# A change to a kernel

A Trainium2 kernel in Tile for eight cores. Each change is traced through the code before it is run; then its result is given, and at the end why.

## The reference

~~~python
import jax, jax.numpy as jnp
from jax import lax
import numpy as np
D_MODEL = 1024
BATCH = 1
SEQ = 128
DEPTH = 1
DEC_BATCH = 1
DEC_SEQ = 512
PAST_LEN = 128
GRID_W = 64
HEAD_DIM = 64
ATTN_DIM = D_MODEL // 2
N_HEADS = ATTN_DIM // HEAD_DIM
N_KV = 2
KV_GROUP = N_HEADS // N_KV
KV_DIM = N_KV * HEAD_DIM
CONV_DIM = D_MODEL - ATTN_DIM
CONV_WIDTH = 3
D_FF = -(-(8 * D_MODEL) // (3 * 256)) * 256
IN_DIM = ATTN_DIM + 2 * KV_DIM + 3 * CONV_DIM
ROT_PAIRS = HEAD_DIM // 4
ROPE_THETA = 10000.0
Q_BLOCK = 128
RMS_EPS = 1e-6
kernel_name = "hymba_diffusion_prefix_step"
def _rms(x, g):
    xf = x.astype(jnp.float32)
    y = xf * lax.rsqrt(jnp.mean(xf * xf, axis=-1, keepdims=True) + RMS_EPS)
    return (y * g.astype(jnp.float32)).astype(x.dtype)
def _axial_rope_tables(n_tokens, dtype):
    rows = n_tokens // GRID_W
    row = jnp.repeat(jnp.arange(rows, dtype=jnp.float32), GRID_W)
    col = jnp.tile(jnp.arange(GRID_W, dtype=jnp.float32), rows)
    inv = 1.0 / (ROPE_THETA ** (jnp.arange(ROT_PAIRS, dtype=jnp.float32) / ROT_PAIRS))
    ang = jnp.stack([row[:, None] * inv, col[:, None] * inv], axis=1)
    return jnp.cos(ang).astype(dtype), jnp.sin(ang).astype(dtype)
def _apply_rope(x, cos, sin):
    b, s, h, _ = x.shape
    xr = x.reshape(b, s, h, 2, 2, ROT_PAIRS)
    x1, x2 = xr[..., 0, :], xr[..., 1, :]
    c = cos[None, :, None]
    sn = sin[None, :, None]
    out = jnp.stack([x1 * c - x2 * sn, x1 * sn + x2 * c], axis=-2)
    return out.reshape(b, s, h, HEAD_DIM)
def _block_attention(q, k, v):
    b, s = q.shape[:2]
    nb = s // Q_BLOCK
    qb = q.reshape(b, nb, Q_BLOCK, N_KV, KV_GROUP, HEAD_DIM).transpose(1, 0, 2, 3, 4, 5)
    scale = HEAD_DIM ** -0.5
    def one_block(qblk):
        sc = jnp.einsum("bqkgd,btkd->bkgqt", qblk, k).astype(jnp.float32) * scale
        p = jax.nn.softmax(sc, axis=-1).astype(v.dtype)
        return jnp.einsum("bkgqt,btkd->bqkgd", p, v)
    out = lax.map(one_block, qb)
    return out.transpose(1, 0, 2, 3, 4, 5).reshape(b, s, ATTN_DIM)
def _short_conv(u, w):
    up = jnp.pad(u, ((0, 0), (1, 1), (0, 0)))
    return w[0] * up[:, :-2] + w[1] * up[:, 1:-1] + w[2] * up[:, 2:]
def _mixer(h, rope, ctx_k, ctx_v, w_in, q_norm, k_norm, conv_w, attn_out_norm, conv_out_norm, w_out):
    b, s, _ = h.shape
    proj = h @ w_in
    q, k, v, gb, gc, u = jnp.split(
        proj, np.cumsum([ATTN_DIM, KV_DIM, KV_DIM, CONV_DIM, CONV_DIM]).tolist(), axis=-1)
    q = _rms(q.reshape(b, s, N_HEADS, HEAD_DIM), q_norm)
    k = _rms(k.reshape(b, s, N_KV, HEAD_DIM), k_norm)
    v = v.reshape(b, s, N_KV, HEAD_DIM)
    if rope is None:
        attn = _block_attention(q, k, v)
    else:
        cos, sin = rope
        q_r = _apply_rope(q, cos, sin)
        k_r = _apply_rope(k, cos, sin)
        k_all = jnp.concatenate([ctx_k, k_r], axis=1)
        v_all = jnp.concatenate([ctx_v, v], axis=1)
        attn = _block_attention(q_r, k_all, v_all)
    y_conv = gb * _short_conv(gc * u, conv_w)
    merged = jnp.concatenate([_rms(attn, attn_out_norm), _rms(y_conv, conv_out_norm)], axis=-1)
    return merged @ w_out, k, v
def _layer(x, cond, rope, ctx_k, ctx_v, norm_mix, norm_ffn, w_ada, b_ada, w_in, q_norm, k_norm,
           conv_w, attn_out_norm, conv_out_norm, w_out, w_gate_up, w_down):
    mod = (jax.nn.silu(cond) @ w_ada + b_ada)[:, None, :]
    sh1, sc1, g1, sh2, sc2, g2 = jnp.split(mod, 6, axis=-1)
    h = _rms(x, norm_mix) * (1 + sc1) + sh1
    mix, k, v = _mixer(h, rope, ctx_k, ctx_v, w_in, q_norm, k_norm, conv_w,
                       attn_out_norm, conv_out_norm, w_out)
    x = x + g1 * mix
    h2 = _rms(x, norm_ffn) * (1 + sc2) + sh2
    gate, up = jnp.split(h2 @ w_gate_up, 2, axis=-1)
    x = x + g2 * ((jax.nn.silu(gate) * up) @ w_down)
    return x, k, v
def setup_float32(seed: int = 0) -> dict:
    key = jax.random.key(0)
    ks = jax.random.split(key, 20)
    f = jnp.float32
    nrm = lambda k, shape, s: jax.random.normal(k, shape, f) * s
    return {
        "x_prompt": nrm(ks[0], (BATCH, SEQ, D_MODEL), 1.0),
        "x_sample": nrm(ks[1], (DEC_BATCH, DEC_SEQ, D_MODEL), 1.0),
        "c": nrm(ks[2], (DEC_BATCH, D_MODEL), 1.0),
        "cache_k": nrm(ks[3], (DEC_BATCH, DEPTH, PAST_LEN, N_KV, HEAD_DIM), 1.0),
        "cache_v": nrm(ks[4], (DEC_BATCH, DEPTH, PAST_LEN, N_KV, HEAD_DIM), 1.0),
        "c_ctx": nrm(ks[5], (D_MODEL,), 1.0),
        "norm_mix": 1.0 + nrm(ks[6], (DEPTH, D_MODEL), 0.02),
        "norm_ffn": 1.0 + nrm(ks[7], (DEPTH, D_MODEL), 0.02),
        "w_ada": nrm(ks[8], (DEPTH, D_MODEL, 6 * D_MODEL), 0.5 * D_MODEL ** -0.5),
        "b_ada": nrm(ks[9], (DEPTH, 6 * D_MODEL), 0.02),
        "w_in": nrm(ks[10], (DEPTH, D_MODEL, IN_DIM), D_MODEL ** -0.5),
        "q_norm": 1.0 + nrm(ks[11], (DEPTH, HEAD_DIM), 0.02),
        "k_norm": 1.0 + nrm(ks[12], (DEPTH, HEAD_DIM), 0.02),
        "conv_w": nrm(ks[13], (DEPTH, CONV_WIDTH, CONV_DIM), CONV_WIDTH ** -0.5),
        "attn_out_norm": 1.0 + nrm(ks[14], (DEPTH, ATTN_DIM), 0.02),
        "conv_out_norm": 1.0 + nrm(ks[15], (DEPTH, CONV_DIM), 0.02),
        "w_out": nrm(ks[16], (DEPTH, D_MODEL, D_MODEL), D_MODEL ** -0.5),
        "w_gate_up": nrm(ks[17], (DEPTH, D_MODEL, 2 * D_FF), D_MODEL ** -0.5),
        "w_down": nrm(ks[18], (DEPTH, D_FF, D_MODEL), D_FF ** -0.5),
    }
def reference_float32(x_prompt, x_sample, c, cache_k, cache_v, c_ctx, norm_mix, norm_ffn, w_ada, b_ada,
              w_in, q_norm, k_norm, conv_w, attn_out_norm, conv_out_norm, w_out, w_gate_up, w_down):
    rope = _axial_rope_tables(x_sample.shape[1], x_sample.dtype)
    cond_ctx = c_ctx[None, :]
    xp = x_prompt
    xs = x_sample
    new_k, new_v = [], []
    for l in range(DEPTH):
        params = (norm_mix[l], norm_ffn[l], w_ada[l], b_ada[l], w_in[l], q_norm[l], k_norm[l],
                  conv_w[l], attn_out_norm[l], conv_out_norm[l], w_out[l], w_gate_up[l], w_down[l])
        xp, k_l, v_l = _layer(xp, cond_ctx, None, None, None, *params)
        new_k.append(k_l)
        new_v.append(v_l)
        xs, _, _ = _layer(xs, c, rope, cache_k[:, l], cache_v[:, l], *params)
    ctx_k = jnp.stack(new_k, axis=1)
    ctx_v = jnp.stack(new_v, axis=1)
    return (xp, xs, ctx_k, ctx_v)
_drawn_inputs = setup_float32
def setup_float32(seed=0):
    import zlib
    import numpy as np
    out = dict(_drawn_inputs(seed))
    spreads = {}
    factors = {'norm_mix': 2.856,
     'norm_ffn': 8.0,
     'q_norm': 8.0,
     'k_norm': 3.159,
     'attn_out_norm': 8.0,
     'conv_out_norm': 8.0}
    for name, (base, spread) in spreads.items():
        noise = np.random.default_rng([zlib.crc32(name.encode()), seed]).standard_normal(out[name].shape)
        drawn = base * np.exp(spread * noise) if base else spread * noise
        out[name] = __import__('jax').numpy.asarray(drawn.astype(out[name].dtype))
    for name, factor in factors.items():
        out[name] = (out[name] * factor).astype(out[name].dtype)
    return out
def setup_inputs():
    return {k: jnp.asarray(v).astype(jnp.bfloat16) for k, v in setup_float32(0).items()}
def reference(**inputs):
    out = reference_float32(**{k: v.astype(jnp.float32) for k, v in inputs.items()})
    return jax.tree.map(lambda v: v.astype(jnp.bfloat16), out)
~~~

## The kernel

This version passes the check below. Parts that the changes do not touch are left out, as marked.

~~~python
import numpy as np
import ml_dtypes
import concourse.bass as bass
from concourse import mybir
BF = mybir.dt.bfloat16
F32 = mybir.dt.float32
AF = mybir.ActivationFunctionType
OP = mybir.AluOpType
AX = mybir.AxisListType
EPS = 1e-6
R8 = ("core_a", "core_b", "hbm")
def input_shard_spec():
    return {
        "x_prompt": (None, R8, None),
        "c": (None, R8),
        "c_ctx": (R8,),
        "w_ada": (None, R8, None),
        "w_down": (None, R8, None),
        "conv_w": (None, None, R8),
        "cache_k": (None, None, None, "core_a", None),
        "cache_v": (None, None, None, "core_a", None),
    }
def _rope():
    inv = 1.0 / (10000.0 ** (np.arange(16, dtype=np.float32) / np.float32(16)))
    pos = np.arange(512)
    row = (pos // 64).astype(np.float32)
    col = (pos % 64).astype(np.float32)
    ang = np.stack([row[:, None] * inv, col[:, None] * inv], axis=1).astype(np.float32)
    c, s = np.cos(ang), np.sin(ang)
    C = np.stack([c, c], axis=2).reshape(4, 128, 64).transpose(1, 0, 2)
    S = np.stack([-s, s], axis=2).reshape(4, 128, 64).transpose(1, 0, 2)
    return np.ascontiguousarray(np.stack([C, S], axis=1)).reshape(128, 512).astype(np.float32)
ID, BD, ON, SEL = 0, 128, 256, 384
NCONST = SEL + 64
def _consts():
    t = np.zeros((128, NCONST), np.float32)
    t[:, ID:ID + 128] = np.eye(128)
    t[:64, BD:BD + 64] = 1.0 / 512
    t[64:, BD + 64:BD + 128] = 1.0 / 512
    t[:, ON:ON + 128] = 1.0 / 1024
    for g in range(2):
        for p in range(128):
            t[p, SEL + g * 32 + g * 16 + p % 16] = 1.0
    return t.astype(ml_dtypes.bfloat16)
FT = [(0, 128), (128, 128), (256, 96)]
GRP = [(0, 0, 16), (1, 16, 32), (1, 48, 32)]
def kernel(tc, ins, outs):
    nc = tc.nc
    V, A, P, T, SY = nc.vector, nc.scalar, nc.gpsimd, nc.tensor, nc.sync
    d_const = nc.inline_tensor(_consts(), name="cst")
    d_rope = nc.inline_tensor(_rope(), name="ropet")
    with tc.sbuf_pool(name="sb", bufs=1) as sb, tc.psum_pool(name="ps", bufs=1) as pp:
        def t_(shape, name, dt=BF, tag=None):
            return sb.tile(shape, dt, name=name, tag=tag or name)
        def ps(shape, bank, dt=F32):
            return pp.tile(shape, dt, name=f"ps{bank}", tag=f"b{bank}")
        m1a = t_([128, 8, 32], "m1a", F32)
        m2a = t_([128, 8, 64], "m2a", F32)
        mg = [t_([128, 8, w], f"mg{i}") for i, (_, _, w) in enumerate(GRP)]
        h2r = [t_([128, 8, 8, w], f"h2r{i}") for i, (_, _, w) in enumerate(GRP)]
        rv = [t_([128, w // 16, 1024], f"rv{i}") for i, (_, _, w) in enumerate(GRP)]
# ... lines 62 to 64 left out
        with tc.collective(replica_groups=[list(range(8))], shared_outs=[s[:] for s in shared],
                           sems=20) as cc, tc.manual_schedule():
            sems = list(cc.sems)
            def send(dst, src, **kw):
                s = sems.pop(0)
                n = cc.remote_dma_broadcast_einops(dst, src, remote_sem=s, **kw)
                return lambda: cc.wait_inc(s, n, acquire=[dst])
# ... lines 72 to 105 left out
            def loads_0():
                SY.dma_start(out=wqkv[:, :, 0, :], in_=win[:, :, bass.ds(pid * 64, 64)])
                SY.dma_start(out=wqkv[:, :, 1, :], in_=win[:, :, bass.ds(grp * 64 + 512, 64)])
            def loads_0b():
                SY.dma_start(out=wqkv[:, :, 2, :], in_=win[:, :, bass.ds(grp * 64 + 640, 64)])
                for t in range(3):
                    SY.dma_start(out=wc[:, :, t, :], in_=win[:, :, bass.ds(pid * 64 + (768 + 512 * t), 64)])
# ... lines 113 to 129 left out
            def loads_2():
                for t in range(2):
                    SY.dma_start(out=wgu[:, :, t, :], in_=wg_d[:, :, bass.ds(pid * 352 + 2816 * t, 352)])
            def loads_3():
                for f, (o, n) in enumerate(FT):
                    SY.dma_start(out=wd[0:n, f, :], in_=ins["w_down"][0, o:o + n, :])
# ... lines 136 to 140 left out
            ident = cst[:, ID:ID + 128]
            def keep_warm(n, bank):
                pt = ps([128, 512], bank)
                for _ in range(n):
                    T.matmul(pt[:], warm[:, 0:128], warm[:], start=True, stop=True)
            def rsqrt(out, src, tmp, scale=1.0):
                A.activation(tmp, src, AF.Ln, scale=scale, bias=eps[0:src.shape[0], :])
                A.activation(out, tmp, AF.Exp, scale=-0.5)
# ... lines 149 to 161 left out
            def ada_bias():
                pvt = ps([128, 56], 7, BF)
                T.transpose(pvt[:], vec[:], cst[0:56, ID:ID + 56])
                V.tensor_copy(vT[:], pvt[:])
                V.tensor_scalar(b8[:], vT[:, 0:48], 0.125, None, OP.mult)
                for o in (8, 32):
                    V.tensor_scalar(b8[:, o:o + 8], b8[:, o:o + 8], 0.125, None, OP.add)
            def ada_send(c0, n, recv, name, w, bank, gate=None):
                pt = ps([128, n, 4], bank)
                for j in range(n):
                    T.matmul(pt[:, j, :], w[:, j * 128:(j + 1) * 128], cs[:].rearrange("p a b -> p (a b)"), start=True, stop=True)
                if c0 == 0:
                    ada_bias()
                part = t_([128, n, 2], name + "p", F32)
                V.tensor_tensor(part[:], pt[:, :, 0:2], b8[:, c0:c0 + n].unsqueeze(2).to_broadcast([128, n, 2]), OP.add)
                V.tensor_tensor(part[:], pt[:, :, 2:4], part[:], OP.add)
                if gate is not None:
                    V.tensor_copy(gate, part[0:1, 0, 0:1])
                return send(recv[:], part[:].rearrange("p a b -> p (a b)"), repeat="R p c -> S p R c")
            def ada_recv(wait, n, recv, name):
                wait()
                m = t_([128, n, 2], name, F32)
                V.tensor_reduce(m[:].rearrange("p a b -> p (a b)"), recv[:].rearrange("p r c -> p c r"), AX.X, OP.add)
                return m
            loads_0()
            w1 = ada_send(0, 16, m1a, "m1", wa, 6, gate=wqkv[0:1, 0, 2, 0:1])
            loads_0b()
            ssx = t_([80, 1], "ssx", F32)
# ... lines 190 to 194 left out
            rsqrt(rx[:, 0:1], ssx[:], rx[:, 1:2], scale=1.0 / 1024)
            V.tensor_scalar(dgf[:], cst[0:80, ID:ID + 80], rx[:, 0:1], None, OP.mult)
            V.tensor_copy(dg[:, 0, :], dgf[:])
            V.tensor_tensor(dg[:, 1, :], dgf[:], dg[:, 0, :], OP.subtract)
            xtp = [ps([128, 2, 80], (6, 7, 3, 5)[q]) for q in range(4)]
            for k in range(8):
                for t in range(2):
                    T.matmul(xtp[k // 2][:, k % 2, :], xo[:, k * 128:(k + 1) * 128], dg[:, t, :], start=(t == 0), stop=(t == 1))
            xT = t_([128, 8, 80], "xT")
            pt = ps([128, 8, 80], 4, BF)
            for k in range(8):
                T.transpose(pt[:, k, :], xo[:, k * 128:(k + 1) * 128], cst[0:80, ID:ID + 80])
            keep_warm(9, 0)
            m1 = ada_recv(w1, 16, m1a, "m1")
            sh1 = m1[:, 0:8, :]
            a1 = t_([128, 8, 2], "a1", F32)
            V.tensor_tensor(a1[:], m1[:, 8:16, :], nm.unsqueeze(2).to_broadcast([128, 8, 2]), OP.mult)
            hown = t_([128, 8, 80], "hown")
            wx = []
            for q in range(2):
                for b in range(2):
                    for kk in range(2):
                        k = 4 * q + 2 * b + kk
                        src = xtp[2 * q + b][:, kk, :]
                        for c, sl in ((1, slice(16, 80)), (0, slice(0, 16))):
                            if b:
                                A.activation(hown[:, k, sl], src[:, sl], AF.Identity, bias=sh1[:, k, c:c + 1], scale=a1[:, k, c:c + 1])
                            else:
                                V.tensor_scalar(hown[:, k, sl], src[:, sl], a1[:, k, c:c + 1], sh1[:, k, c:c + 1], OP.mult, OP.add)
                wx.append(send(hX[q][:], hown[:, 4 * q:4 * q + 4, :], repeat="R p k t -> S p R k t"))
            V.tensor_copy(rtab[0:1, 0, 0, 0:1], hown[0:1, 7, 0:1])
            loads_1()
# ... lines 227 to 231 left out
            def relayout(k):
                q, kk = k // 4, k % 4
                A.copy(hP[:, k, :].rearrange("p (r u) -> p r u", r=8), hX[q][:, :, kk, 0:16])
                V.tensor_copy(hS[:, k, :].rearrange("p (g r u) -> p r g u", g=2, r=8),
                              hX[q][:, :, kk, 16:80].rearrange("p r (g u) -> p r g u", g=2))
# ... lines 237 to 247 left out
            def half(ap, h):
                r = ap.rearrange("p t (a h i) -> p t a h i", a=2, h=2)
                return r[:, :, :, h, :]
            for h in range(2):
                P.tensor_copy(half(gks[:], h), half(gkf[:], 1 - h))
            CT = t_([128, 4, 2, 64], "CT", F32)
            ST = t_([128, 4, 2, 64], "ST", F32)
# ... lines 255 to 257 left out
            pq = pp.tile([128, 4, 256], F32, name="pq", tag="b12")
            catT = [t_([128, 8, w], f"catT{i}") for i, (_, _, w) in enumerate(GRP)]
            def conv_z(n, gcs, u, name):
                z = t_([128, n + 2], name + "z", F32)
                V.memset(z[64:128, 0:1], 0.0)
                V.memset(z[64:128, n + 1:n + 2], 0.0)
                q = n // 2
                for h in range(2):
                    V.tensor_tensor(z[64:128, 1 + q * h:1 + q * h + q], gcs[64:128, q * h:q * h + q], u[64 * h:64 * h + 64, :], OP.mult)
                y = t_([128, n], name + "y", F32)
                A.activation(y[64:128, :], z[64:128, 1:n + 1], AF.Copy, scale=vT2[64:128, 17:18])
                return z, y
            def conv_y(zy, o, n, gb, dst):
                z, y = zy
                ys = y[64:128, o:o + n]
                V.scalar_tensor_tensor(ys, z[64:128, o:o + n], vT2[64:128, 16:17], ys, OP.mult, OP.add)
                V.scalar_tensor_tensor(ys, z[64:128, o + 2:o + n + 2], vT2[64:128, 18:19], ys, OP.mult, OP.add)
                V.tensor_tensor(dst[64:128], ys.rearrange("p (s u) -> p s u", s=8), gb.rearrange("p (s u) -> p s u", s=8), OP.mult)
# ... lines 276 to 308 left out
            pdum = ps([128, 512], 5)
            def dummy(n):
                for _ in range(n):
                    T.matmul(pdum[:], warm[:, 0:128], warm[:], start=True, stop=True)
# ... lines 313 to 317 left out
            kvo = t_([128, 2, 2, 64], "kvo")
            def rope1(a, sl):
                V.tensor_tensor(tcs[:, a, sl], pqv[:, sl, a, :], CT[:, sl, a, :], OP.mult)
                for h in range(2):
                    V.tensor_tensor(half(tss[:, a, sl], h), half(pqv[:, sl, a, :], 1 - h), half(ST[:, sl, a, :], h), OP.mult)
                V.tensor_tensor(tcs[:, a, sl], tcs[:, a, sl], tss[:, a, sl], OP.add)
            def rope2(a, sl):
                n = sl.stop - sl.start
                V.tensor_tensor(qkr[:, a, sl], tcs[:, a, sl], rr[:, 0, a, sl].unsqueeze(2).to_broadcast([128, n, 64]), OP.mult)
            lo, hi = slice(0, 2), slice(2, 4)
            gcs = t_([128, 512], "csg", F32)
            gps = t_([128, 128], "gps", F32)
            A.activation(sqs[:, :, 1, :], pqv[:, :, 1, :], AF.Square)
            V.tensor_tensor(tcs[:, 1], pqv[:, :, 1, :], CT[:, :, 1, :], OP.mult)
            V.tensor_reduce(ss[:, 1, :], sqs[:, :, 1, :], AX.X, OP.add)
            A.activation(sqs[:, :, 0, :], pqv[:, :, 0, :], AF.Square)
            rsqrt(rr[:, 0, 1], ss[:, 1], rr[:, 1, 1], scale=1.0 / 64)
            for h in range(2):
                V.tensor_tensor(half(tss[:, 1], h), half(pqv[:, :, 1, :], 1 - h), half(ST[:, :, 1, :], h), OP.mult)
            V.tensor_tensor(tcs[:, 1], tcs[:, 1], tss[:, 1], OP.add)
            A.copy(gcs[64:128, :], pcA[64:128, :])
            rope2(1, slice(0, 4))
            for j in range(4):
                T.transpose(pkt[:, j, :], qkr[:, 1, j, :], ident)
            V.tensor_reduce(ss[:, 0, :], sqs[:, :, 0, :], AX.X, OP.add)
            rsqrt(rr[:, 0, 0], ss[:, 0], rr[:, 1, 0], scale=1.0 / 64)
            A.copy(kTa[:, 0:5, :], pkt[:, 0:5, :])
            A.copy(vaug[:, 0:4, 0:64], pqv[:, :, 2, :])
            dummy(4)
            rope1(0, lo)
            rope2(0, lo)
            for j in range(2):
                T.transpose(pqt[:, j, :], qkr[:, 0, j, :], ident)
            A.copy(qTa[:, 0:2, :], pqt[:, 0:2, :])
            dummy(1)
            A.activation(sqp[:, 0:2, :].rearrange("p a b -> p (a b)"), pP[:, 0:128], AF.Square)
            rope1(0, hi)
            rope2(0, hi)
            V.tensor_reduce(ssp[:, 0:2], sqp[:, 0:2], AX.X, OP.add)
            A.copy(gps[64:128, :], pP[64:128, 192:320])
            rsqrt(rrp[:, 0, 0:2], ssp[:, 0:2], rrp[:, 1, 0:2], scale=1.0 / 64)
            sc = ps([128, 4, 128], 5)
            s01 = pp.tile([128, 2, 512], F32, name="s01", tag="b12")
            nmj = t_([128, 4, 2], "nmj", F32)
            nmx = t_([128, 5], "nmx")
            pTj = t_([128, 2, 5, 256], "pTj")
            rec = t_([64, 2, 2, 256], "rec", F32)
            s2 = ps([128, 512], 6)
            s3 = ps([128, 512], 7)
            sj = [s01[:, 0, :], s01[:, 1, :], s2[:], s3[:]]
            def scores(j):
                T.matmul(sj[j], qTa[:, j, :], kTa[:, 0:4, :].rearrange("p a b -> p (a b)"), start=True, stop=True)
                T.matmul(sc[:, j, :], qTa[:, j, :], kTa[:, 4, :], start=True, stop=True, skip_group_check=True)
            def maxes(j):
                V.tensor_reduce(nmj[:, j, 0:1], sj[j], AX.X, OP.max, negate=True)
                V.tensor_reduce(nmj[:, j, 1:2], sc[:, j, :], AX.X, OP.max, negate=True)
                V.tensor_tensor(nmx[:, j:j + 1], nmj[:, j, 0:1], nmj[:, j, 1:2], OP.min)
            def pass2(h, s4, sl, between=None):
                q2 = qTa[:, 2 * h:2 * h + 2, :].rearrange("p a b -> p (a b)")
                for b in (2, 0, 1):
                    ii = range(2 * b, min(2 * b + 2, 5))
                    for i in ii:
                        T.matmul(s4[i], kTa[:, i, :], q2, start=(i % 2 == 0), stop=False, skip_group_check=True)
                    for i in ii:
                        for j in range(2):
                            jj = 2 * h + j
                            T.matmul(s4[i][:, j * 128:(j + 1) * 128], nmx[:, jj:jj + 1].to_broadcast([128, 128]), ident,
                                     start=False, stop=True, skip_group_check=True)
                for q, (ap, i0, n) in enumerate(sl):
                    A.activation(pTj[:, h, i0:i0 + n, :], ap, AF.Exp)
                    if q == 0 and between is not None:
                        between(0, st0b[:, 1, :])
            def values_mm(h, po):
                for i in range(5):
                    T.matmul(po, vaug[:, i, :], pTj[:, h, i, :], start=(i == 0), stop=(i == 4), skip_group_check=True)
            def values_ln(h, po):
                A.activation(rec[:, h, 0, :], po[64:128], AF.Ln)
                A.activation(rec[:, h, 1, :], rec[:, h, 0, :], AF.Exp, scale=-1.0)
            def values_mul(h, po):
                V.tensor_tensor(catT[1 + h][0:64], po[0:64].rearrange("p (s u) -> p s u", s=8),
                                rec[:, h, 1, :].rearrange("p (s u) -> p s u", s=8), OP.mult)
            kvs = t_([128, 2, 64], "kvs", F32)
            scores(0)
            scores(1)
            for j in range(2, 4):
                T.transpose(pqt[:, j, :], qkr[:, 0, j, :], ident)
            for t in (1, 0):
                V.scalar_tensor_tensor(qkp[:, t, :], pP[:, t * 64:t * 64 + 64], rrp[:, 0, t:t + 1], gkf[:, t, :], OP.mult, OP.mult)
            T.transpose(pqv2[:], vec2[:], cst[0:19, ID:ID + 19])
            T.transpose(pkt[:, 5, :], qkp[:, 1, :], ident)
            T.transpose(pqt[:, 4, :], qkp[:, 0, :], ident)
            A.copy(qTa[:, 2:5, :], pqt[:, 2:5, :])
            A.copy(vT2[:], pqv2[:])
            A.copy(kTa[:, 5, :], pkt[:, 5, :])
            gpb = t_([64, 128], "gpb", F32)
            zc = conv_z(512, gcs, pU[:, 0:256], "cs")
            zp = conv_z(128, gps, pU[:, 256:320], "cp")
            maxes(0)
            maxes(1)
            A.copy(vaug[:, 5, 0:64], pP[:, 128:192])
            A.copy(gpb[:], pP[0:64, 192:320])
            A.copy(kvs[:].rearrange("p a b -> p (a b)"), pP[:, 320:448])
            scores(2)
            scores(3)
            pa = ps([128, 4, 128], 0)
            T.matmul(pa[:, 0, :], qTa[:, 4, :], kTa[:, 5, :], start=True, stop=True)
            for _ in range(12):
                T.matmul(pa[:, 3, :], warm[:, 0:128], warm[:, 0:128], start=True, stop=True, skip_group_check=True)
            st0 = pp.tile([128, 2, 512], F32, name="st0", tag="b12")
            st0b = ps([128, 2, 256], 4)
            hv = st0[:].rearrange("p a (b c) -> p (a b) c", b=2)
            pass2(0, [hv[:, i, :] for i in range(4)] + [st0b[:, 0, :]],
                  [(st0b[:, 0, :].unsqueeze(1), 4, 1), (hv[:, 0:2, :], 0, 2), (hv[:, 2:4, :], 2, 2)])
            maxes(2)
            maxes(3)
            w2 = ada_send(16, 32, m2a, "m2", wa2, 5)
            values_mm(0, st0b[:, 1, :])
            values_ln(0, st0b[:, 1, :])
            V.tensor_reduce(nmx[:, 4:5], pa[:, 0, :], AX.X, OP.max, negate=True)
            st1 = [ps([128, 2, 256], b) for b in (6, 7, 5)]
            pass2(1, [st1[i // 2][:, i % 2, :] for i in range(5)],
                  [(st1[2][:, 0:1, :], 4, 1), (st1[0][:], 0, 2), (st1[1][:], 2, 2)])
            conv_y(zc, 0, 256, pcA[0:64, 0:256], catT[1])
            values_mul(0, st0b[:, 1, :])
            wmg = [None] * 3
            wmg[1] = send(mg[1][:], catT[1][:], rearrange="R p S c -> S p R c")
            G2 = t_([128, 2, 1024], "G2", F32)
            xmb = t_([128, 8, 80], "xmb")
            dtile = {}
            def dense(i, out):
                c, o, w = GRP[i]
                m = mg[i]
                pda, pdb = [d[:, 0:5 * w].rearrange("p (n t) -> p n t", n=5) for d in dtile[i]]
                msq = t_([128, 8, w], f"msq{i}")
                A.activation(msq[:], m[:], AF.Square)
                mgg = t_([128, 8, w], f"mgg{i}")
                V.tensor_tensor(mgg[:], m[:], vT2[:, 8:16].unsqueeze(2).to_broadcast([128, 8, w]), OP.mult)
                for r in range(8):
                    T.matmul(pda[:, 4, :], cst[:, BD:BD + 128], msq[:, r, :], start=(r == 0), stop=(r == 7), skip_group_check=True)
                rr = t_([128, 4, w], f"rrd{i}", F32)
                rsqrt(rr[:, 0, :], pda[:, 4, :], rr[:, 1, :])
                mgs = t_([128, 8, w], f"mgs{i}")
                V.tensor_tensor(mgs[:], mgg[:], rr[:, 0, :].unsqueeze(1).to_broadcast([128, 8, w]), OP.mult)
                yield
                xm = t_([128, 8, w], f"xm{i}", F32)
                xsq = t_([128, 8, w], f"xsq{i}")
                xa = t_([128, 8, w], f"xa{i}", F32)
                for n2 in range(2):
                    sl = slice(n2 * 4, n2 * 4 + 4)
                    for n in range(4):
                        nn = n2 * 4 + n
                        for r in range(8):
                            T.matmul((pda, pdb)[n2][:, n, :], wo[:, r, nn * 128:(nn + 1) * 128], mgs[:, r, :], start=(r == 0), stop=(r == 7), skip_group_check=True)
                    yield
                for n2 in range(2):
                    sl = slice(n2 * 4, n2 * 4 + 4)
                    V.tensor_tensor(xm[:, sl, :], (pda, pdb)[n2][:, 0:4, :], m2[:, sl, c:c + 1].to_broadcast([128, 4, w]), OP.mult)
                    V.tensor_tensor(xm[:, sl, :], xm[:, sl, :], xT[:, sl, o:o + w], OP.add)
                    A.activation(xsq[:, sl, :], xm[:, sl, :], AF.Square)
                    V.tensor_tensor(xa[:, sl, :], xm[:, sl, :], a2[:, sl, c:c + 1].to_broadcast([128, 4, w]), OP.mult)
                yield
                for nn in range(8):
                    T.matmul(pdb[:, 4, :], cst[:, ON:ON + 128], xsq[:, nn, :], start=(nn == 0), stop=(nn == 7), skip_group_check=True)
                rsqrt(rr[:, 2, :], pdb[:, 4, :], rr[:, 3, :])
                V.tensor_tensor(xa[:], xa[:], rr[:, 2, :].unsqueeze(1).to_broadcast([128, 8, w]), OP.mult)
                h2 = t_([128, 8, w], f"h2{i}")
                V.tensor_tensor(h2[:], xa[:], m2[:, 8:16, c:c + 1].to_broadcast([128, 8, w]), OP.add)
                A.copy(xmb[:, :, o:o + w], xm[:])
                out.append(send(h2r[i][:], h2[:], repeat="R p k t -> S p R k t"))
                yield
            act = [t_([128, 3, w // 16, 8, 16], f"act{i}") for i, (_, _, w) in enumerate(GRP)]
            gu = {}
            def gate_up(i, f, pg, pu):
                _, _, w = GRP[i]
                fo, fm = FT[f]
                for (pt, t) in ((pg, 0), (pu, 1)):
                    for k in range(8):
                        T.matmul(pt[0:fm, :], wgu[:, k, t, fo:fo + fm], h2r[i][:, :, k, :], start=(k == 0), stop=(k == 7), skip_group_check=True)
            def glu(i, f, pg, pu):
                _, _, w = GRP[i]
                ng = w // 16
                fo, fm = FT[f]
                sg = sb.tile([128, 8 * w], F32, name="sg", tag=f"sg{i}", bufs=2)
                A.activation(sg[0:fm, :], pg[0:fm, :], AF.Silu)
                V.tensor_tensor(act[i][0:fm, f].rearrange("p g r u -> p r g u"),
                                pu[0:fm, :].rearrange("p (r g u) -> p r g u", r=8, g=ng),
                                sg[0:fm, :].rearrange("p (r g u) -> p r g u", r=8, g=ng), OP.mult)
            pdn = [t_([128, w // 16, 1024], f"pd{i}", tag=("pd0", "sh1", "pd2")[i]) for i, (_, _, w) in enumerate(GRP)]
            dring = [0]
            def down(i):
                c, _, w = GRP[i]
                for g in range(w // 16):
                    for n in range(2):
                        pt = ps([128, 512], (3, 4)[dring[0] % 2])
                        dring[0] += 1
                        for f, (fo, fm) in enumerate(FT):
                            T.matmul(pt[:], act[i][0:fm, f, g].rearrange("p r u -> p (r u)"), wd[0:fm, f, n * 512:(n + 1) * 512], start=(f == 0), stop=(f == 2))
                        V.tensor_tensor(pdn[i][:, g, n * 512:(n + 1) * 512], pt[:], G2[:, c, n * 512:(n + 1) * 512], OP.mult)
                return send(rv[i][:], pdn[i][:], rearrange="R (S u) g n -> S (R u) g n")
            gbase = [0, 32, 64]
            def final(i):
                c, o, w = GRP[i]
                ng = w // 16
                fo_t = t_([w, 1024], f"fo{i}")
                for n in range(2):
                    pt = ps([w, 512], (0, 4)[n])
                    for j in range(4):
                        T.matmul(pt[:, j * 128:(j + 1) * 128], xmb[:, n * 4 + j, o:o + w], ident, start=(j == 0), stop=False, skip_group_check=True)
                    for g in range(ng):
                        T.matmul(pt[:], cst[:, SEL + g * 32:SEL + g * 32 + w], rv[i][:, g, n * 512:(n + 1) * 512], start=False, stop=(g == ng - 1), skip_group_check=True)
                    A.copy(fo_t[:, n * 512:(n + 1) * 512], pt[:])
                b = gbase[i]
                return send(gall[b:b + w], fo_t[:], repeat="R p n -> S p R n")
            def store(i, wait):
                wait()
                if i == 0:
                    SY.dma_start(out=outs[0][0].rearrange("(r u) n -> u r n", u=16), in_=gall[0:16])
                else:
                    SY.dma_start(out=outs[1][0].rearrange("(h r v) n -> h v r n", h=2, r=8)[i - 1], in_=gall[32 * i:32 * i + 32])
            def g2rows(ci):
                for n in range(2):
                    pt = ps([128, 512], 6 + n)
                    for j in range(4):
                        T.matmul(pt[:, j * 128:(j + 1) * 128], g2b[:, n * 4 + j, ci:ci + 1].to_broadcast([128, 128]), ident, start=True, stop=True)
                    A.copy(G2[:, ci, n * 512:(n + 1) * 512], pt[:])
            wh = []
            dP, d0, d1 = dense(0, wh), dense(1, wh), dense(2, wh)
            def step(d, n=1):
                for _ in range(n):
                    next(d)
            m2 = ada_recv(w2, 32, m2a, "m2")
            wmg[1]()
            conv_y(zc, 256, 256, pcA[0:64, 256:512], catT[2])
            a2 = t_([128, 8, 2], "a2", F32)
            V.tensor_tensor(a2[:], m2[:, 16:24, :], nf.unsqueeze(2).to_broadcast([128, 8, 2]), OP.mult)
            g2b = t_([128, 8, 2], "g2b")
            V.tensor_copy(g2b[:], m2[:, 24:32, :])
            dtile[1] = [ps([128, 512], 4)[:], ps([128, 512], 3)[:]]
            step(d0)
            T.matmul(pa[:, 1, :], kTa[:, 5, :], qTa[:, 4, :], start=True, stop=False, skip_group_check=True)
            T.matmul(pa[:, 1, :], nmx[:, 4:5].to_broadcast([128, 128]), ident, start=False, stop=True, skip_group_check=True)
            pTp = t_([128, 128], "pTp")
            A.activation(pTp[:], pa[:, 1, :], AF.Exp)
            values_mm(1, st1[2][:, 1, :])
            values_ln(1, st1[2][:, 1, :])
            T.matmul(pa[:, 2, :], vaug[:, 5, :], pTp[:], start=True, stop=True, skip_group_check=True)
            recp = t_([64, 2, 128], "recp", F32)
            A.activation(recp[:, 0, :], pa[64:128, 2, :], AF.Ln)
            A.activation(recp[:, 1, :], recp[:, 0, :], AF.Exp, scale=-1.0)
            step(d0)
            step(d0)
            values_mul(1, st1[2][:, 1, :])
            wmg[2] = send(mg[2][:], catT[2][:], rearrange="R p S c -> S p R c")
            conv_y(zp, 0, 128, gpb[:], catT[0])
            V.tensor_tensor(catT[0][0:64], pa[0:64, 2, :].rearrange("p (s u) -> p s u", s=8),
                            recp[:, 1, :].rearrange("p (s u) -> p s u", s=8), OP.mult)
            wmg[0] = send(mg[0][:], catT[0][:], rearrange="R p S c -> S p R c")
            for q in (2, 0):
                wmg[q]()
            step(d0)
            pb12 = pp.tile([128, 2, 512], F32, name="pb12", tag="b12")
            dtile[0] = [pb12[:, 0, :], pb12[:, 1, :]]
            step(d0)
            g2rows(1)
            g2rows(0)
            dtile[2] = [ps([128, 512], 6)[:], ps([128, 512], 7)[:]]
            step(d1, 3)
            step(dP, 1)
            step(d1, 1)
            step(dP, 2)
            step(d1, 1)
            step(dP, 1)
            wh[0]()
            gb = {}
            for f in range(3):
                gb[f] = ps([128, 2, 256], (5, 0, 4)[f])
            gate_up(1, 0, gb[0][:, 0, :], gb[0][:, 1, :])
            step(dP, 1)
            for f in range(1, 3):
                gate_up(1, f, gb[f][:, 0, :], gb[f][:, 1, :])
            A.activation(sqp[:, 2, :], kvs[:, 0, :], AF.Square)
            V.tensor_reduce(ssp[:, 2:3], sqp[:, 2, :], AX.X, OP.add)
            rsqrt(rrp[:, 0, 2:3], ssp[:, 2:3], rrp[:, 1, 2:3], scale=1.0 / 64)
            V.scalar_tensor_tensor(kvo[:, 0, 1, :], kvs[:, 0, :], rrp[:, 0, 2:3], gkf[:, 1, :], OP.mult, OP.mult)
            V.tensor_copy(kvo[:, 1, 1, :], kvs[:, 1, :])
            V.tensor_copy(kvo[:, 0, 0, :], qkp[:, 1, :])
            V.tensor_copy(kvo[:, 1, 0, :], vaug[:, 5, 0:64])
            for t in range(2):
                SY.dma_start(out=outs[2 + t][0, 0], in_=kvo[:, t])
            for f in range(3):
                glu(1, f, gb[f][:, 0, :], gb[f][:, 1, :])
            gpp = pp.tile([128, 2, 512], F32, name="gpp", tag="b12")
            gp3 = [gpp[:, 0, 0:256], gpp[:, 1, 0:256], ps([128, 256], 3)[:]]
            wh[1]()
            wh[2]()
            for f in range(3):
                gate_up(0, f, gp3[f][:, 0:128], gp3[f][:, 128:256])
                glu(0, f, gp3[f][:, 0:128], gp3[f][:, 128:256])
            wr1 = down(1)
            wr0 = down(0)
            for f in range(3):
                gb[f] = ps([128, 2, 256], (5, 6, 7)[f])
                gate_up(2, f, gb[f][:, 0, :], gb[f][:, 1, :])
                glu(2, f, gb[f][:, 0, :], gb[f][:, 1, :])
                if f == 1:
                    wr1()
                    wg1 = final(1)
            wr0()
            wg0 = final(0)
            store(1, wg1)
            c, o, w = GRP[2]
            fo_t = t_([w, 1024], "fo2")
            pf = pp.tile([128, 2, 512], F32, name="pf", tag="b12")
            CH = ((0, 512), (512, 256), (768, 256))
            wr = []
            fin = []
            for q, (n0, nn) in enumerate(CH):
                for g in range(2):
                    pt = ps([128, 512], (3, 4)[g])
                    for f, (fo, fm) in enumerate(FT):
                        T.matmul(pt[:, 0:nn], act[2][0:fm, f, g].rearrange("p r u -> p (r u)"), wd[0:fm, f, n0:n0 + nn], start=(f == 0), stop=(f == 2))
                    V.tensor_tensor(pdn[2][:, g, n0:n0 + nn], pt[:, 0:nn], G2[:, c, n0:n0 + nn], OP.mult)
                wr.append(send(rv[2][:, :, n0:n0 + nn], pdn[2][:, :, n0:n0 + nn], rearrange="R (S u) g n -> S (R u) g n"))
                if q == 0:
                    store(0, wg0)
            wg = []
            for q, (n0, nn) in enumerate(CH):
                wr[q]()
                b, c0 = n0 // 512, n0 % 512
                for j in range(nn // 128):
                    T.matmul(pf[0:w, b, c0 + j * 128:c0 + (j + 1) * 128], xmb[:, n0 // 128 + j, o:o + w], ident, start=(j == 0 and c0 == 0), stop=False, skip_group_check=True)
                for g in range(2):
                    T.matmul(pf[0:w, b, c0:c0 + nn], cst[:, SEL + g * 32:SEL + g * 32 + w], rv[2][:, g, n0:n0 + nn], start=False, stop=(g == 1), skip_group_check=True)
                (A.copy if q == 1 else V.tensor_copy)(fo_t[:, n0:n0 + nn], pf[0:w, b, c0:c0 + nn])
                wg.append(send(gall[64:96, :, n0:n0 + nn], fo_t[:, n0:n0 + nn], repeat="R p n -> S p R n"))
            for q, (n0, nn) in enumerate(CH):
                wg[q]()
                SY.dma_start(out=outs[1][0].rearrange("(h r v) n -> h v r n", h=2, r=8)[1][:, :, n0:n0 + nn],
                             in_=gall[64:96, :, n0:n0 + nn])
~~~

## The check

Each version is built for the chip and then run in the instruction-level simulator with its race detector on. The run must end, and the outputs must be finite and agree with the reference within bounds. A version can fail by a data race, a semaphore race, a deadlock, NaN or inf, wrong values, a read of memory that it has not written, or a refusal by the build. The simulator fills memory that was never written with NaN and refuses most reads of bytes that still belong to an earlier tile. Tile gives a tile its slot at its first write; tiles of one tag take their slots in the order in which the code first writes them, while other ready work may be reordered; a deadlock over slots is found when the kernel is built. The race detector takes semaphore waits and drains, with what follows from them, as order. Queue order serves between TensorE's matmuls and transposes, except in the row-tile case below; on another engine it does not order a compute instruction's write after an earlier compute instruction's read, whatever the distance. It also counts as data races, when nothing orders them, two engines on one PSUM bank and 32-partition quadrant, reads included; two matmuls from different row tiles of one tiling mode into one bank and quadrant; and two Pool instructions in which different Q7 cores both read or both write the same 16 partitions, the cores being counted from each operand's start partition. A wait on an engine's compute instruction covers its earlier compute instructions. Most reads of SBUF or PSUM bytes last written under another tensor's name are refused, padding included.

## Change 1, to the kernel above

~~~diff
--- before.py
+++ after.py
@@ -204,7 +204,7 @@
             pt = ps([128, 8, 80], 4, BF)
             for k in range(8):
                 T.transpose(pt[:, k, :], xo[:, k * 128:(k + 1) * 128], cst[0:80, ID:ID + 80])
-            keep_warm(9, 0)
+            keep_warm(7, 0)
             m1 = ada_recv(w1, 16, m1a, "m1")
             sh1 = m1[:, 0:8, :]
             a1 = t_([128, 8, 2], "a1", F32)
@@ -336,14 +336,15 @@
                 V.tensor_tensor(half(tss[:, 1], h), half(pqv[:, :, 1, :], 1 - h), half(ST[:, :, 1, :], h), OP.mult)
             V.tensor_tensor(tcs[:, 1], tcs[:, 1], tss[:, 1], OP.add)
             A.copy(gcs[64:128, :], pcA[64:128, :])
+            A.copy(vaug[:, 0:4, 0:64], pqv[:, :, 2, :])
             rope2(1, slice(0, 4))
             for j in range(4):
                 T.transpose(pkt[:, j, :], qkr[:, 1, j, :], ident)
             V.tensor_reduce(ss[:, 0, :], sqs[:, :, 0, :], AX.X, OP.add)
             rsqrt(rr[:, 0, 0], ss[:, 0], rr[:, 1, 0], scale=1.0 / 64)
             A.copy(kTa[:, 0:5, :], pkt[:, 0:5, :])
-            A.copy(vaug[:, 0:4, 0:64], pqv[:, :, 2, :])
-            dummy(4)
+            for j in range(32):
+                T.matmul(pdum[:, j * 4:j * 4 + 4], wa2[:, j * 128:(j + 1) * 128], cs[:].rearrange("p a b -> p (a b)"), start=True, stop=True)
             rope1(0, lo)
             rope2(0, lo)
             for j in range(2):
@@ -353,12 +354,17 @@
             A.activation(sqp[:, 0:2, :].rearrange("p a b -> p (a b)"), pP[:, 0:128], AF.Square)
             rope1(0, hi)
             rope2(0, hi)
+            part2 = t_([128, 32, 2], "m2p", F32)
+            pd4 = pdum[:, 0:128].rearrange("p (n c) -> p n c", c=4)
+            V.tensor_tensor(part2[:], pd4[:, :, 0:2], b8[:, 16:48].unsqueeze(2).to_broadcast([128, 32, 2]), OP.add)
+            V.tensor_tensor(part2[:], pd4[:, :, 2:4], part2[:], OP.add)
+            w2 = send(m2a[:], part2[:].rearrange("p a b -> p (a b)"), repeat="R p c -> S p R c")
             V.tensor_reduce(ssp[:, 0:2], sqp[:, 0:2], AX.X, OP.add)
             A.copy(gps[64:128, :], pP[64:128, 192:320])
             rsqrt(rrp[:, 0, 0:2], ssp[:, 0:2], rrp[:, 1, 0:2], scale=1.0 / 64)
             sc = ps([128, 4, 128], 5)
             s01 = pp.tile([128, 2, 512], F32, name="s01", tag="b12")
-            nmj = t_([128, 4, 2], "nmj", F32)
+            nmj = t_([128, 2, 4], "nmj", F32)
             nmx = t_([128, 5], "nmx")
             pTj = t_([128, 2, 5, 256], "pTj")
             rec = t_([64, 2, 2, 256], "rec", F32)
@@ -367,11 +373,14 @@
             sj = [s01[:, 0, :], s01[:, 1, :], s2[:], s3[:]]
             def scores(j):
                 T.matmul(sj[j], qTa[:, j, :], kTa[:, 0:4, :].rearrange("p a b -> p (a b)"), start=True, stop=True)
+            def scores_c(j):
                 T.matmul(sc[:, j, :], qTa[:, j, :], kTa[:, 4, :], start=True, stop=True, skip_group_check=True)
-            def maxes(j):
-                V.tensor_reduce(nmj[:, j, 0:1], sj[j], AX.X, OP.max, negate=True)
-                V.tensor_reduce(nmj[:, j, 1:2], sc[:, j, :], AX.X, OP.max, negate=True)
-                V.tensor_tensor(nmx[:, j:j + 1], nmj[:, j, 0:1], nmj[:, j, 1:2], OP.min)
+            def max_s(j):
+                V.tensor_reduce(nmj[:, 0, j:j + 1], sj[j], AX.X, OP.max, negate=True)
+            def max_c(h):
+                sl = slice(2 * h, 2 * h + 2)
+                V.tensor_reduce(nmj[:, 1, sl], sc[:, sl, :], AX.X, OP.max, negate=True)
+                V.tensor_tensor(nmx[:, sl], nmj[:, 0, sl], nmj[:, 1, sl], OP.min)
             def pass2(h, s4, sl, between=None):
                 q2 = qTa[:, 2 * h:2 * h + 2, :].rearrange("p a b -> p (a b)")
                 for b in (2, 0, 1):
@@ -398,7 +407,9 @@
                                 rec[:, h, 1, :].rearrange("p (s u) -> p s u", s=8), OP.mult)
             kvs = t_([128, 2, 64], "kvs", F32)
             scores(0)
+            scores_c(0)
             scores(1)
+            scores_c(1)
             for j in range(2, 4):
                 T.transpose(pqt[:, j, :], qkr[:, 0, j, :], ident)
             for t in (1, 0):
@@ -412,8 +423,9 @@
             gpb = t_([64, 128], "gpb", F32)
             zc = conv_z(512, gcs, pU[:, 0:256], "cs")
             zp = conv_z(128, gps, pU[:, 256:320], "cp")
-            maxes(0)
-            maxes(1)
+            max_s(0)
+            max_s(1)
+            max_c(0)
             A.copy(vaug[:, 5, 0:64], pP[:, 128:192])
             A.copy(gpb[:], pP[0:64, 192:320])
             A.copy(kvs[:].rearrange("p a b -> p (a b)"), pP[:, 320:448])
@@ -421,16 +433,18 @@
             scores(3)
             pa = ps([128, 4, 128], 0)
             T.matmul(pa[:, 0, :], qTa[:, 4, :], kTa[:, 5, :], start=True, stop=True)
-            for _ in range(12):
+            for _ in range(8):
                 T.matmul(pa[:, 3, :], warm[:, 0:128], warm[:, 0:128], start=True, stop=True, skip_group_check=True)
             st0 = pp.tile([128, 2, 512], F32, name="st0", tag="b12")
             st0b = ps([128, 2, 256], 4)
             hv = st0[:].rearrange("p a (b c) -> p (a b) c", b=2)
             pass2(0, [hv[:, i, :] for i in range(4)] + [st0b[:, 0, :]],
                   [(st0b[:, 0, :].unsqueeze(1), 4, 1), (hv[:, 0:2, :], 0, 2), (hv[:, 2:4, :], 2, 2)])
-            maxes(2)
-            maxes(3)
-            w2 = ada_send(16, 32, m2a, "m2", wa2, 5)
+            max_s(2)
+            max_s(3)
+            scores_c(2)
+            scores_c(3)
+            max_c(1)
             values_mm(0, st0b[:, 1, :])
             values_ln(0, st0b[:, 1, :])
             V.tensor_reduce(nmx[:, 4:5], pa[:, 0, :], AX.X, OP.max, negate=True)
@@ -438,6 +452,13 @@
             pass2(1, [st1[i // 2][:, i % 2, :] for i in range(5)],
                   [(st1[2][:, 0:1, :], 4, 1), (st1[0][:], 0, 2), (st1[1][:], 2, 2)])
             conv_y(zc, 0, 256, pcA[0:64, 0:256], catT[1])
+            conv_y(zp, 0, 128, gpb[:], catT[0])
+            m2 = ada_recv(w2, 32, m2a, "m2")
+            a2 = t_([128, 8, 2], "a2", F32)
+            V.tensor_tensor(a2[:], m2[:, 16:24, :], nf.unsqueeze(2).to_broadcast([128, 8, 2]), OP.mult)
+            g2b = t_([128, 8, 2], "g2b")
+            V.tensor_copy(g2b[:], m2[:, 24:32, :])
+            conv_y(zc, 256, 256, pcA[0:64, 256:512], catT[2])
             values_mul(0, st0b[:, 1, :])
             wmg = [None] * 3
             wmg[1] = send(mg[1][:], catT[1][:], rearrange="R p S c -> S p R c")
@@ -508,7 +529,7 @@
                 c, _, w = GRP[i]
                 for g in range(w // 16):
                     for n in range(2):
-                        pt = ps([128, 512], (3, 4)[dring[0] % 2])
+                        pt = ps([128, 512], (5, 0, 4, 3)[dring[0] % 4])
                         dring[0] += 1
                         for f, (fo, fm) in enumerate(FT):
                             T.matmul(pt[:], act[i][0:fm, f, g].rearrange("p r u -> p (r u)"), wd[0:fm, f, n * 512:(n + 1) * 512], start=(f == 0), stop=(f == 2))
@@ -520,7 +541,7 @@
                 ng = w // 16
                 fo_t = t_([w, 1024], f"fo{i}")
                 for n in range(2):
-                    pt = ps([w, 512], (0, 4)[n])
+                    pt = ps([w, 512], (0, 5)[n])
                     for j in range(4):
                         T.matmul(pt[:, j * 128:(j + 1) * 128], xmb[:, n * 4 + j, o:o + w], ident, start=(j == 0), stop=False, skip_group_check=True)
                     for g in range(ng):
@@ -535,23 +556,17 @@
                 else:
                     SY.dma_start(out=outs[1][0].rearrange("(h r v) n -> h v r n", h=2, r=8)[i - 1], in_=gall[32 * i:32 * i + 32])
             def g2rows(ci):
+                pt = pp.tile([128, 2, 512], F32, name="pg2", tag="b12")
                 for n in range(2):
-                    pt = ps([128, 512], 6 + n)
                     for j in range(4):
-                        T.matmul(pt[:, j * 128:(j + 1) * 128], g2b[:, n * 4 + j, ci:ci + 1].to_broadcast([128, 128]), ident, start=True, stop=True)
-                    A.copy(G2[:, ci, n * 512:(n + 1) * 512], pt[:])
+                        T.matmul(pt[:, n, j * 128:(j + 1) * 128], g2b[:, n * 4 + j, ci:ci + 1].to_broadcast([128, 128]), ident, start=True, stop=True)
+                (A.copy if ci else V.tensor_copy)(G2[:, ci, :], pt[:].rearrange("p a b -> p (a b)"))
             wh = []
             dP, d0, d1 = dense(0, wh), dense(1, wh), dense(2, wh)
             def step(d, n=1):
                 for _ in range(n):
                     next(d)
-            m2 = ada_recv(w2, 32, m2a, "m2")
             wmg[1]()
-            conv_y(zc, 256, 256, pcA[0:64, 256:512], catT[2])
-            a2 = t_([128, 8, 2], "a2", F32)
-            V.tensor_tensor(a2[:], m2[:, 16:24, :], nf.unsqueeze(2).to_broadcast([128, 8, 2]), OP.mult)
-            g2b = t_([128, 8, 2], "g2b")
-            V.tensor_copy(g2b[:], m2[:, 24:32, :])
             dtile[1] = [ps([128, 512], 4)[:], ps([128, 512], 3)[:]]
             step(d0)
             T.matmul(pa[:, 1, :], kTa[:, 5, :], qTa[:, 4, :], start=True, stop=False, skip_group_check=True)
@@ -568,33 +583,30 @@
             step(d0)
             values_mul(1, st1[2][:, 1, :])
             wmg[2] = send(mg[2][:], catT[2][:], rearrange="R p S c -> S p R c")
-            conv_y(zp, 0, 128, gpb[:], catT[0])
             V.tensor_tensor(catT[0][0:64], pa[0:64, 2, :].rearrange("p (s u) -> p s u", s=8),
                             recp[:, 1, :].rearrange("p (s u) -> p s u", s=8), OP.mult)
             wmg[0] = send(mg[0][:], catT[0][:], rearrange="R p S c -> S p R c")
             for q in (2, 0):
                 wmg[q]()
             step(d0)
+            dtile[2] = [ps([128, 512], 6)[:], ps([128, 512], 7)[:]]
+            step(d0)
+            step(d1, 1)
+            step(d1, 2)
             pb12 = pp.tile([128, 2, 512], F32, name="pb12", tag="b12")
             dtile[0] = [pb12[:, 0, :], pb12[:, 1, :]]
-            step(d0)
-            g2rows(1)
-            g2rows(0)
-            dtile[2] = [ps([128, 512], 6)[:], ps([128, 512], 7)[:]]
-            step(d1, 3)
+            step(d1, 1)
             step(dP, 1)
             step(d1, 1)
-            step(dP, 2)
-            step(d1, 1)
-            step(dP, 1)
             wh[0]()
             gb = {}
             for f in range(3):
                 gb[f] = ps([128, 2, 256], (5, 0, 4)[f])
             gate_up(1, 0, gb[0][:, 0, :], gb[0][:, 1, :])
+            step(dP, 3)
+            gate_up(1, 1, gb[1][:, 0, :], gb[1][:, 1, :])
             step(dP, 1)
-            for f in range(1, 3):
-                gate_up(1, f, gb[f][:, 0, :], gb[f][:, 1, :])
+            gate_up(1, 2, gb[2][:, 0, :], gb[2][:, 1, :])
             A.activation(sqp[:, 2, :], kvs[:, 0, :], AF.Square)
             V.tensor_reduce(ssp[:, 2:3], sqp[:, 2, :], AX.X, OP.add)
             rsqrt(rrp[:, 0, 2:3], ssp[:, 2:3], rrp[:, 1, 2:3], scale=1.0 / 64)
@@ -606,19 +618,22 @@
                 SY.dma_start(out=outs[2 + t][0, 0], in_=kvo[:, t])
             for f in range(3):
                 glu(1, f, gb[f][:, 0, :], gb[f][:, 1, :])
-            gpp = pp.tile([128, 2, 512], F32, name="gpp", tag="b12")
-            gp3 = [gpp[:, 0, 0:256], gpp[:, 1, 0:256], ps([128, 256], 3)[:]]
             wh[1]()
             wh[2]()
+            gp3 = [ps([128, 256], (3, 6, 7)[f])[:] for f in range(3)]
             for f in range(3):
                 gate_up(0, f, gp3[f][:, 0:128], gp3[f][:, 128:256])
+                if f == 0:
+                    g2rows(1)
+                    g2rows(0)
                 glu(0, f, gp3[f][:, 0:128], gp3[f][:, 128:256])
             wr1 = down(1)
             wr0 = down(0)
+            g3 = pp.tile([128, 2, 512], F32, name="g3", tag="b12")
+            gp = [ps([128, 2, 256], 6), ps([128, 2, 256], 7), g3[:, 0, :].rearrange("p (a b) -> p a b", a=2)]
             for f in range(3):
-                gb[f] = ps([128, 2, 256], (5, 6, 7)[f])
-                gate_up(2, f, gb[f][:, 0, :], gb[f][:, 1, :])
-                glu(2, f, gb[f][:, 0, :], gb[f][:, 1, :])
+                gate_up(2, f, gp[f][:, 0, :], gp[f][:, 1, :])
+                glu(2, f, gp[f][:, 0, :], gp[f][:, 1, :])
                 if f == 1:
                     wr1()
                     wg1 = final(1)
@@ -627,7 +642,7 @@
             store(1, wg1)
             c, o, w = GRP[2]
             fo_t = t_([w, 1024], "fo2")
-            pf = pp.tile([128, 2, 512], F32, name="pf", tag="b12")
+            pf = [ps([w, 512], b) for b in (6, 7, 5)]
             CH = ((0, 512), (512, 256), (768, 256))
             wr = []
             fin = []
@@ -643,12 +658,11 @@
             wg = []
             for q, (n0, nn) in enumerate(CH):
                 wr[q]()
-                b, c0 = n0 // 512, n0 % 512
                 for j in range(nn // 128):
-                    T.matmul(pf[0:w, b, c0 + j * 128:c0 + (j + 1) * 128], xmb[:, n0 // 128 + j, o:o + w], ident, start=(j == 0 and c0 == 0), stop=False, skip_group_check=True)
+                    T.matmul(pf[q][:, j * 128:(j + 1) * 128], xmb[:, n0 // 128 + j, o:o + w], ident, start=(j == 0), stop=False, skip_group_check=True)
                 for g in range(2):
-                    T.matmul(pf[0:w, b, c0:c0 + nn], cst[:, SEL + g * 32:SEL + g * 32 + w], rv[2][:, g, n0:n0 + nn], start=False, stop=(g == 1), skip_group_check=True)
-                (A.copy if q == 1 else V.tensor_copy)(fo_t[:, n0:n0 + nn], pf[0:w, b, c0:c0 + nn])
+                    T.matmul(pf[q][:, 0:nn], cst[:, SEL + g * 32:SEL + g * 32 + w], rv[2][:, g, n0:n0 + nn], start=False, stop=(g == 1), skip_group_check=True)
+                (A.copy if q != 1 else V.tensor_copy)(fo_t[:, n0:n0 + nn], pf[q][:, 0:nn])
                 wg.append(send(gall[64:96, :, n0:n0 + nn], fo_t[:, n0:n0 + nn], repeat="R p n -> S p R n"))
             for q, (n0, nn) in enumerate(CH):
                 wg[q]()
~~~

### Trace

1. Hunks in order.
- `keep_warm(9, 0)` becomes 7: bank 0 filler.
- `vaug[:, 0:4, 0:64]` copy moves up on ScalarE. `dummy(4)` becomes 32 matmuls of `wa2` by `cs` into `pdum[:, 0:128]`, bank 5.
- New `part2` ("m2p") reads `pdum`; `w2` send moves here. `nmj` becomes [128, 2, 4].
- `scores`/`maxes` split into `scores_c`, `max_s`, `max_c`, with call sites moved; filler goes 12 to 8.
- `ada_send(16, 32, ...)` on bank 5 removed; `ada_recv`, `a2`, `g2b` and two `conv_y` calls move up.
- `down` ring is banks 5, 0, 4, 3; `final` uses 0, 5; `g2rows` uses tag b12.
- Dense steps reordered; `gp3` on 3, 6, 7; `gp` on 6, 7, b12; `pf` on 6, 7, 5.

2. `keep_warm`: the tile is written 7 times and never read. Closed.

3. `vaug` copy: source `pqv[:, :, 2, :]`, destination `vaug[:, 0:4, 0:64]`; the next reader is `values_mm(0, ...)`. `pq` is complete by then, since `pqv[:, :, 1, :]` was read by the Square and comes from the same projection tile. The copy only moves earlier on its own engine, ahead of `rsqrt(rr[:, 0, 0], ...)`. Closed.

4. The 32 matmuls. j=0 writes `pdum` columns 0:4, j=15 columns 60:64, j=31 columns 124:128; weights `wa2[:, 0:128]` up to `wa2[:, 3968:4096]`. Each has start and stop, so each overwrites its own columns. The Trainium skill's PSUM page says `first_mm` clears bits and not data over the bank, so 32 starts in one bank leave the earlier columns standing. The `wa2` load is in partly omitted code (`loads_1` or nearby); the old `ada_send` read the same tile under the same name.

5. Who touches `pdum` between those matmuls and the reader? Hunk 2 is `-336,14`: it covers old lines 336 to 349 and ends on `for j in range(2):`. Hunk 3 starts at old line 353, `A.activation(sqp[:, 0:2, :]...`. Old lines 350 to 352 are therefore unchanged: `T.transpose(pqt[:, j, :], ...)`, `A.copy(qTa[:, 0:2, :], ...)` and `dummy(1)`. Only `dummy(4)` was removed.

6. What does the surviving `dummy(1)` do? Its body is `T.matmul(pdum[:], warm[:, 0:128], warm[:], start=True, stop=True)`. `pdum` is [128, 512], so all 512 columns are written, 0:128 among them. With `start=True` the output overwrites rather than adds (PSUM page of the Trainium skill). `pdum` is the same tile, not a new one on tag b5.

7. Could the reader run before the dummy? `V.tensor_tensor(part2[:], pd4[:, :, 0:2], ...)` is traced after `dummy(1)` and reads bytes it writes, so Tile makes it wait for that matmul. The TensorE writes also land in issue order by the same page: 32 modulation matmuls, two transposes, then the dummy. So `pd4` holds `warm[:, 0:128].T @ warm` in columns 0:128 on every schedule; the 32 results are lost.

8. Size of the error. `part2` becomes two warm columns plus `b8[:, 16:48]`, and `m2a` collects that from all eight cores. `m2` carries g1 (0:8), sh2 (8:16), sc2 (16:24) and g2 (24:32). The contents of `warm` are in omitted lines. If zero, `m2` is the summed bias alone: gates near 0.02 deviation, while the true `silu(cond) @ w_ada` has weights of deviation 0.5/32 over 1024 terms, of order 0.3. If nonzero, the gates hold products unrelated to `cond`. Either way `xp` and `xs`, which are x plus gate times mix and FFN, go far off. Nothing here produces a NaN: the dummy product is written and `b8` is finite.

9. Could a build failure or deadlock come earlier? Scores: `sc` on bank 5 gets its first write in `scores_c(0)`, after both `part2` reads. `max_c(0)` reads `sc[:, 0:2]` after scores_c 0 and 1; `nmj[:, 1, 0:2]` matches the [128, 2] result. `pass2(0)` needs `nmx` 0 and 1, written there. `scores_c(2)` and `(3)` follow on TensorE without waiting on anything later, and `max_c(1)` precedes `st1[2]` on bank 5. `st0` on b12 follows `max_s(0)` and `(1)`; banks 6 and 7 follow `max_s(2)` and `(3)`. No cycle.

10. Moved receive: `w2` is sent before `wmg[1]`, the same order on every core, and the number of sends is unchanged, so `sems` is not exhausted. `m2`, `a2` and `g2b` are written before the first `dense` use. `conv_y(zc, 256, ...)` still reads `pcA` before `dtile[1]`; `conv_y(zp, ...)` reads `gpb`, copied earlier. `m2p` is now made once.

11. Dense steps: d0 takes 1+1+1+1+1=5, d1 1+2+1+1=5, dP 1+3+1=5, matching five yields each. Sends finish d0, d1, dP, so `wh[0]` is group 1, `wh[1]` group 2 and `wh[2]` group 0; both of the latter are awaited before `gate_up(0, ...)`.

12. Late banks: `pg2` on b12 follows dP's last read of `pb12`, and is read by one copy per call before reuse. `down` walks 5, 0, 4, 3, then 5, 0; banks 5, 0, 4 were drained by `glu(1, ...)` and bank 3 by `glu(0, 0, ...)`. `final(1)` takes 0 and 5 after those multiplies. `g3` follows `pg2`. `pf` takes 6 and 7 after `glu(2, 0)` and `glu(2, 1)`, and 5 after `final(0)`. For q=2 the columns are 0:256 of its own bank, with start at j=0. Closed.

13. Weighing: the only fault found is the surviving `dummy(1)`, which overwrites `pdum[:, 0:128]` between the modulation matmuls and `part2`. It is ordered, hence neither a race nor a hang, and certain on every schedule. The forecast is a run to the end with finite outputs that disagree with the reference in `xp` and `xs`.

Verdict before the run: it gives wrong values (chance of passing: 3 in 100).

### Result

The version gave wrong values.

~~~text
AssertionError: relative error 9.992066e-01 > 2e-2
assert 0.9992065665819757 < 0.02
~~~

## Trying a fix

Steps 5 to 7 found it: `dummy(1)` rewrites all 512 columns of `pdum` before `part2` reads 0:128. The relative error of 9.992066e-01 against 2e-2 fits gates that have lost their product with `cs`. The results must stand until both `part2` additions, so the leftover filler goes.

~~~diff
--- before.py
+++ after.py
@@ -351,5 +351,4 @@
                 T.transpose(pqt[:, j, :], qkr[:, 0, j, :], ident)
             A.copy(qTa[:, 0:2, :], pqt[:, 0:2, :])
-            dummy(1)
             A.activation(sqp[:, 0:2, :].rearrange("p a b -> p (a b)"), pP[:, 0:128], AF.Square)
             rope1(0, hi)
~~~

Without the filler, the last writes of `pdum[:, 0:128]` are the 32 modulation matmuls, and both `part2` additions read them before `sc` takes bank 5. The patch adds no tile, semaphore or instruction, and nothing reads the filler's output. The remaining risk is a second value fault behind the first, in the reordered maxima or the new late banks; the printed order shows none, so a pass is likely. Chance of passing: 90 in 100.

The patched version passed the check.

The pass confirms that the filler caused the wrong values, and the patch cures the fault; the patched version was not run on a chip. It gives up one filler matmul between the transposes. Moving `dummy(1)` below the second `part2` addition is another place to mend (not run). The forecast's "nothing reads the filler's output" is false of the failing version: the two `part2` additions between them read columns 0 to 127 of it.

## Why change 1 failed

The deciding rule is on the PSUM page of the Trainium skill: a matmul with `first_mm` overwrites its outputs, and PSUM writes land in issue order. Before the change, `ada_send(16, 32, m2a, "m2", wa2, 5)` took its own bank 5 tile after the dummies and read it with no filler between. A chip overwrites in the same way, so it would be harmed too (not run).

The trace in hindsight. The forecast was right, by the real cause. Steps 5 to 7 decided it: the hunk headers show that `dummy(1)` survives between the 32 matmuls and `part2`.

Step 8 is false where it says "`m2` is the summed bias alone": `b8[:, 32:40]` also gains 0.125 per core, so over eight cores columns 16:24 of `m2` are bias plus 1. The verdict is unaffected.

Step 3's "comes from the same projection tile" and the bank that step 10 implies for `pcA` rest on left-out lines, as does step 4's `wa2` load, which it says. The contents of `warm` stay open. The pass of the patched version settles, for the simulator, the doubts of steps 9 to 12; the trace named no second fault.

To carry over. When useful matmuls replace filler and write into the filler's own PSUM tile, list every remaining filler call up to the last read of the result, including calls in unchanged lines between hunks. A `start=True` matmul in order overwrites without any race.
